# A change to a kernel

A Trainium2 kernel in Tile for eight cores. Each change is traced through the code before it is run; then its result is given, and at the end why.

## The inputs

From the reference program:

~~~python
D_MODEL = 1024
BATCH = 1
SEQ = 512
DEPTH = 2
CHUNK = 64
N_HEADS_DN = 8
HEAD_DIM_DN = 128
KEY_WIDTH = N_HEADS_DN * HEAD_DIM_DN
SHORT_CONV = 4
CONV_CH = D_MODEL
DW_WIDTH = 31
D_FF = 2816
IN_COLS = 4 * KEY_WIDTH + 2 * N_HEADS_DN + 2 * CONV_CH + 2 * D_MODEL
EPS = 1e-6
kernel_name = 'hybrid_gdn_conformer_macaron_trunk'
_drawn_inputs = setup_float32
def setup_float32(seed: int = 0) -> dict:
    key = jax.random.key(0)
    ks = jax.random.split(key, 24)
    def nrm(k, shape, scale):
        return jax.random.normal(k, shape, jnp.float32) * scale
    def gain(k, shape):
        return 1.0 + 0.02 * jax.random.normal(k, shape, jnp.float32)
    dt = jnp.exp(jax.random.uniform(ks[9], (DEPTH, N_HEADS_DN), jnp.float32,
                                    minval=float(np.log(1e-3)), maxval=float(np.log(1e-1))))
    return {
        'x': nrm(ks[0], (BATCH, SEQ, D_MODEL), 1.0),
        'ffn1_norm': gain(ks[1], (DEPTH, D_MODEL)),
        'ffn1_w_gate': nrm(ks[2], (DEPTH, D_MODEL, D_FF), D_MODEL ** -0.5),
        'ffn1_w_up': nrm(ks[3], (DEPTH, D_MODEL, D_FF), D_MODEL ** -0.5),
        'ffn1_w_down': nrm(ks[4], (DEPTH, D_FF, D_MODEL), D_FF ** -0.5),
        'mix_norm': gain(ks[5], (DEPTH, D_MODEL)),
        'w_in': nrm(ks[6], (DEPTH, D_MODEL, IN_COLS), D_MODEL ** -0.5),
        'qkv_conv_w': nrm(ks[7], (DEPTH, SHORT_CONV, 3 * KEY_WIDTH), SHORT_CONV ** -0.5),
        'a_log': jnp.log(jax.random.uniform(ks[8], (DEPTH, N_HEADS_DN), jnp.float32,
                                            minval=1.0, maxval=16.0)),
        'dt_bias': dt + jnp.log(-jnp.expm1(-dt)),
        'head_norm': gain(ks[10], (DEPTH, HEAD_DIM_DN)),
        'w_a_out': nrm(ks[11], (DEPTH, KEY_WIDTH, D_MODEL), KEY_WIDTH ** -0.5),
        'dw_conv_w': nrm(ks[12], (DEPTH, DW_WIDTH, CONV_CH), DW_WIDTH ** -0.5),
        'dw_conv_b': nrm(ks[13], (DEPTH, CONV_CH), 0.02),
        'conv_norm': gain(ks[14], (DEPTH, CONV_CH)),
        'w_b_out': nrm(ks[15], (DEPTH, CONV_CH, D_MODEL), CONV_CH ** -0.5),
        'w_o': nrm(ks[16], (DEPTH, D_MODEL, D_MODEL), D_MODEL ** -0.5),
        'ffn2_norm': gain(ks[17], (DEPTH, D_MODEL)),
        'ffn2_w_gate': nrm(ks[18], (DEPTH, D_MODEL, D_FF), D_MODEL ** -0.5),
        'ffn2_w_up': nrm(ks[19], (DEPTH, D_MODEL, D_FF), D_MODEL ** -0.5),
        'ffn2_w_down': nrm(ks[20], (DEPTH, D_FF, D_MODEL), D_FF ** -0.5),
        'final_norm': gain(ks[21], (D_MODEL,)),
    }
def setup_float32(seed=0):
    import zlib
    import numpy as np
    out = dict(_drawn_inputs(seed))
    spreads = {}
    factors = {'ffn1_norm': 4.189,
     'mix_norm': 3.152,
     'head_norm': 24.451,
     'dw_conv_b': 11.435,
     'conv_norm': 36.358,
     'ffn2_norm': 15.62,
     'final_norm': 20.375}
    for name, (base, spread) in spreads.items():
        noise = np.random.default_rng([zlib.crc32(name.encode()), seed]).standard_normal(out[name].shape)
        drawn = base * np.exp(spread * noise) if base else spread * noise
        out[name] = __import__('jax').numpy.asarray(drawn.astype(out[name].dtype))
    for name, factor in factors.items():
        out[name] = (out[name] * factor).astype(out[name].dtype)
    return out
def setup_inputs():
    return {k: jnp.asarray(v).astype(jnp.bfloat16) for k, v in setup_float32(0).items()}
~~~

## The kernel

This version passes the check below. Parts that the changes do not touch are left out, as marked.

~~~python
import collections
import heapq
import random
import einops
import ml_dtypes
import numpy as np
from concourse import bass, mybir
BF = mybir.dt.bfloat16
F32 = mybir.dt.float32
FR = mybir.dt.float32r
I32 = mybir.dt.int32
ACT = mybir.ActivationFunctionType
OP = mybir.AluOpType
GROUPS = [list(range(8))]
EPS = 1e-6
D = 1024
NL = 2
NB = 4
TB = 128
TO = TB // 8
FF = 352
FT = [(0, 128), (128, 128), (256, 96)]
NLEV = 7
VT = 4
PSB = 8
LAT = {("PE", "ACT"): 0.21, ("PE", "DVE"): 0.21, ("DVE", "PE"): 0.2, ("ACT", "PE"): 0.22, ("POOL", "PE"): 0.25,
       ("DVE", "ACT"): 0.15, ("DVE", "DVE"): 0.135, ("ACT", "DVE"): 0.17, ("ACT", "ACT"): 0.15, ("POOL", "DVE"): 0.1,
       ("POOL", "ACT"): 0.1, ("POOL", "POOL"): 0.11, ("DVE", "POOL"): 0.17, ("ACT", "POOL"): 0.19}
TICK = 3.41333
TICK0 = -1.69
SERVES = {"Exp": (0,), "Tanh": (0, 18), "Silu": (18,), "Softplus": (24,)}
LOAD = 1.29
CORES = ("core_a", "core_b", "hbm")
# ... lines 34 to 49 left out
class _Ref:
    def __init__(self, tile, ops, arr, plo, phi, fshape=None):
        self.tile, self.ops, self.arr, self.plo, self.phi = tile, ops, arr, plo, phi
        self.fshape = fshape
    def _with(self, op, arr, plo=None, phi=None):
        return _Ref(self.tile, self.ops + (op,), arr, self.plo if plo is None else plo, self.phi if phi is None else phi)
    def __getitem__(self, idx):
        if not isinstance(idx, tuple):
            idx = (idx,)
        lo, hi = self.plo, self.phi
        p = idx[0]
        if isinstance(p, slice):
            a, b, _ = p.indices(hi - lo)
            lo, hi = lo + a, lo + b
        arr = self.arr[(slice(None),) + tuple(idx[1:])]
        return self._with(lambda x: x[idx], arr, lo, hi)
    def rearrange(self, pat, **kw):
        return self._with(lambda x: x.rearrange(pat, **kw), einops.rearrange(self.arr, pat, **kw))
    def unsqueeze(self, i):
        return self._with(lambda x: x.unsqueeze(i), np.expand_dims(self.arr, i))
    def to_broadcast(self, shape):
        return self._with(lambda x: x.to_broadcast(shape), np.broadcast_to(self.arr, (1,) + tuple(shape[1:])))
    def bitcast(self, dt):
        return self._with(lambda x: x.bitcast(dt), self.arr)
    @property
    def n(self):
        return int(self.arr.size)
    def mask(self):
        m = np.zeros(self.tile.n, np.uint8)
        m[self.arr.ravel()] = 1
        return int.from_bytes(np.packbits(m).tobytes(), "big")
    def get(self):
        x = self.tile.get()
        for op in self.ops:
            x = op(x)
        return x
class _Tile(_Ref):
    def __init__(self, pool, shape, dt, name, tag=None, bufs=1, psum=False):
        n = int(np.prod(shape[1:]))
        self.n_, self.dt, self.psum, self.pool = n, dt, psum, pool
        self.shape, self.name, self.tag, self.bufs = shape, name, tag, bufs
        self.real, self.hist, self.users, self.left = None, [], set(), 0
        self.alive = False
        super().__init__(self, (), np.arange(n).reshape([1] + list(shape[1:])), 0, shape[0])
    @property
    def n(self):
        return self.n_
    def get(self):
        if self.real is None:
            kw = dict(name=self.name)
            if self.tag:
                kw.update(tag=self.tag)
                if self.bufs:
                    kw.update(bufs=self.bufs)
            self.real = self.pool.tile(self.shape, self.dt, **kw)
        return self.real
class _Op:
    def __init__(self, eng, emit, dur, lat):
        self.eng, self.emits, self.dur, self.lat = eng, [emit], dur, lat
        self.preds, self.succs, self.dma = {}, [], 0.0
        self.inst, self.tiles, self.prio, self.start, self.fin = None, set(), 0.0, 0.0, 0.0
        self.blk, self.manual, self.alt = 0, [], None
        self.cols, self.key, self.func = 0, None, None
class _Recorder:
    ENGS = ("PE", "DVE", "ACT", "POOL", "SP")
    def __init__(self, tc, nc):
        self.tc, self.nc, self.ops, self.open_mm = tc, nc, [], None
        self.blk, self.key = 0, None
    def touch(self, op, ref, write):
        t = ref.tile
        m = ref.mask()
        for (o, om, lo, hi, w) in t.hist:
            if o is not op and (write or w) and lo < ref.phi and ref.plo < hi and om & m:
                op.preds[o] = op.preds.get(o, False) or w
        if write:
            t.hist = [h for h in t.hist if not (h[1] | m == m and ref.plo <= h[2] and h[3] <= ref.phi)]
        t.hist.append((op, m, ref.plo, ref.phi, write))
        t.users.add(op)
        op.tiles.add(t)
    def add(self, eng, emit, dur, reads, writes, lat=0.1):
        op = _Op(eng, emit, dur, lat)
        op.blk, op.key = self.blk, self.key
        for r in reads:
            self.touch(op, r, False)
        for w in writes:
            self.touch(op, w, True)
        self.ops.append(op)
        return op
# ... lines 138 to 154 left out
    def call(self, eng, real, fn, args, kw):
        refs = [a for a in args if isinstance(a, _Ref)]
        out = kw.get("out", args[0] if args else None)
        writes = [out] if isinstance(out, _Ref) else []
        if isinstance(kw.get("accum_out"), _Ref):
            writes.append(kw["accum_out"])
        reads = [r for r in refs + [v for v in kw.values() if isinstance(v, _Ref)] if not any(r is w for w in writes)]
        def res(v):
            return v.get() if isinstance(v, _Ref) else v
        def emit():
            return getattr(real, fn)(*[res(a) for a in args], **{k: res(v) for k, v in kw.items()})
# ... lines 166 to 171 left out
        if eng == "PE":
# ... lines 173 to 176 left out
            grp = self.open_mm
            stop = kw.get("stop", True)
            if grp is not None and grp[1].tile is out.tile and grp[2] < 8:
                op = grp[0]
# ... lines 181 to 183 left out
                for r in reads:
                    self.touch(op, r, False)
                self.touch(op, out, True)
                grp[2] += 1
            else:
# ... lines 189 to 205 left out
        def get(v):
            return v.get() if isinstance(v, _Ref) else v
        def on_act():
            kw = {} if scale is None else {"scale": get(scale)}
            return nc.scalar.activation(out.get(), in_.get(), ACT.Copy, **kw)
        def on_dve():
            if scale is None:
                return nc.vector.tensor_copy(out.get(), in_.get())
            return nc.vector.tensor_scalar(out.get(), in_.get(), get(scale), None, op0=OP.mult)
# ... lines 215 to 224 left out
    def engine(self, eng, real):
        rec = self
        class E:
            def __getattr__(self, fn):
                return lambda *a, **kw: rec.call(eng, real, fn, a, kw)
        return E()
    def link(self):
        ops = self.ops
        for i, o in enumerate(ops):
            o.idx = i
            for p in o.preds:
                p.succs.append(o)
        for o in reversed(ops):
            o.path = max([s.path for s in o.succs], default=0.0) + (o.dur if not o.dma else o.dlat + o.dma + 0.35) + o.lat
    def schedule(self, weight):
# ... lines 240 to 259 left out
        def post(o):
            o.on = o.eng
            for e in (o.alt or (o.eng,)):
                ready[e].append(o)
# ... lines 264 to 267 left out
        def slots_ok(o):
            for t in o.tiles:
                if t.tag and not t.alive:
                    key = id(t.pool), t.tag
                    if free.setdefault(key, t.bufs or PSB) <= 0:
                        return False
                    if free[key] == 1:
# ... lines 275 to 277 left out
                        if q[0] is not t:
                            return False
            return True
        def bank_ok(o, e):
            for t in o.banks:
                if t.last and t.last[0] != e and t.last[1] + LAT.get((t.last[0], e), 0.2) > now + 1e-9:
                    return False
            return True
        while left:
            while done_q and done_q[0][0] <= now + 1e-9:
# ... lines 288 to 293 left out
            for e in self.ENGS:
# ... lines 295 to 315 left out
                for t in o.tiles:
                    if t.tag and not t.alive:
                        t.alive = True
                        free[id(t.pool), t.tag] -= 1
                if o.func and e == "ACT" and table not in SERVES[o.func]:
                    table = SERVES[o.func][0]
                    dur += LOAD
                if e == "PE":
                    todo, at = float(o.cols), now
                    while True:
                        while at >= tick + TICK - 1e-9:
                            full = cols >= 3060
# ... lines 328 to 352 left out
                left -= 1
                progress = True
                heapq.heappush(done_q, (o.fin, o.idx, o))
                for s in o.succs:
# ... lines 357 to 380 left out
    def best(self, trials):
# ... lines 382 to 385 left out
        for i in range(trials):
# ... lines 387 to 393 left out
            self.pen = pen = rng.choice((0.0, 1.0, 2.0, 4.0)) if i < trials // 2 else win[2][2]
            got = self.schedule(lambda o: lead * (NB - 1 - o.blk) + bias.get(o.key or "", 0.0))
            if self.debug:
                print(i, round(lead, 2), round(got[0], 2), round(win[0], 2))
# ... lines 398 to 400 left out
    def emit(self):
# ... lines 402 to 404 left out
        with self.tc.manual_schedule():
            for o, _, e in order:
# ... lines 407 to 411 left out
                for m in o.manual:
                    self.tc.add_manual_dep(o.inst.ins, m.inst.ins.name, mybir.DependencyInfo(mybir.DependencyClass.Sync, mybir.DependencyReason.DATA), reason="bulk load throttle")
def _tables():
# ... lines 415 to 420 left out
    for lev in range(NLEV):
# ... lines 422 to 425 left out
        masks.append(full.reshape(128, -1, 2, s)[:, :, 1].reshape(128, 64))
    ones = np.ones((128, 128), np.float32)
    small = np.concatenate([ident, ones] + masks + [np.tile(np.eye(TO, dtype=np.float32), (8, 64 // TO))], axis=1).astype(ml_dtypes.bfloat16)
    return np.concatenate([u, neg, pos, ident, ones], axis=1), small
def kernel(tc, ins, outs):
    nc = tc.nc
# ... lines 432 to 437 left out
    with contextlib.ExitStack() as st:
        def sb(name, bufs=1):
            return st.enter_context(tc.sbuf_pool(name=name, bufs=bufs))
        cp, wp, rp, kp = sb("const"), sb("weights"), sb("recv"), sb("work")
        psp = st.enter_context(tc.psum_pool(name="ps", bufs=8))
        _emit(tc, nc, ins, out, pid, tab, cp, wp, rp, kp, psp, nsem)
def _emit(tc, nc, ins, out, pid, tab, cp, wp, rp, kp, psp, nsem):
    rec = _Recorder(tc, nc)
    V, S, G, P, SP = (rec.engine(e, r) for e, r in (("DVE", nc.vector), ("ACT", nc.scalar), ("POOL", nc.gpsimd), ("PE", nc.tensor), ("SP", nc.sync)))
    def mm(shape, dt=F32):
        return _Tile(psp, shape, dt, "ps", "ps", None, True)
    gd = mm
    def wk(name, shape, dt=BF, bufs=4):
        return _Tile(kp, shape, dt, name, name, bufs)
    def act(o, i, f, **kw):
        return S.activation(o, i, f, **kw)
    def bc(ap, shape):
        return ap.to_broadcast(shape)
    xg = [[_Tile(rp, [128, 8, TO, 8], BF, f"xg{b}_{i}") for i in range(2)] for b in range(NB)]
    pr = [_Tile(rp, [128, 8, 8, TO], BF, f"pr{b}") for b in range(NB)]
    og = [_Tile(rp, [128, 8, TB], BF, f"og{b}") for b in range(NB)]
    cg = [_Tile(rp, [128, 8, 8, TO], BF, f"cg{b}") for b in range(NB)]
    ca = [_Tile(rp, [128, 8, TO], BF, f"ca{b}") for b in range(NB)]
    mgr = [_Tile(rp, [128, 8, TO], F32, f"mgr{b}") for b in range(NB)]
    shared = [t[:] for L in (*xg, pr, og, cg, ca, mgr) for t in L]
    shared = [t.get() for t in shared]
    with tc.collective(replica_groups=GROUPS, shared_outs=shared, sems=nsem) as cc:
        xin = ins["x"]
        tabs = _Tile(cp, [128, 5 * 128], F32, "tabs")
        tabs_b = _Tile(cp, [128, 6, 128], BF, "tabs_b")
        Ut, negm, posm, onesf = tabs[:, 0:128], tabs[:, 128:256], tabs[:, 256:384], tabs[:, 512:640]
        ident, ones, identf = tabs_b[:, 0, :], tabs_b[:, 1, :], tabs[:, 384:512]
        prow = _Tile(kp, [128, 2, 128], BF, "prow")
        V.memset(prow[:], 0.0)
        wz = _Tile(kp, [128, 512], BF, "wz")
        V.memset(wz[:], 0.0)
        pz = mm([128, 512])
        for i in range(8):
            rec.open_mm = None
            P.matmul(pz[:], wz[:, 0:128], wz[:], start=True, stop=True)
        warm = _Tile(kp, [128, 1], F32, "warm")
        V.memset(warm[:], 0.0)
        act(warm[:], warm[:], ACT.Exp)
        tb3 = tab[1][:, :].rearrange("p (a b) -> p a b", b=128)
        ldx = [_Tile(kp, [128, 1024], BF, "xnat", "fpt", 4) for b in range(NB)]
        def load_x(b):
            SP.dma_start(out=ldx[b][:], in_=xin[0, b * TB:(b + 1) * TB, :])
        load_x(0)
        SP.dma_start(out=tabs_b[:, 0:2, :], in_=tb3[:, 0:2, :])
        SP.dma_start(out=prow[0:16, 0, :], in_=ins["ffn1_norm"][:, :].flatten().rearrange("(a b) -> a b", b=128))
        bulk = []
        def ld(dst, src, throttle=True, depth=2, slow=1.0):
            o = SP.dma_start(out=dst, in_=src)
            o.dma *= slow
            if throttle and len(bulk) >= depth:
                o.preds[bulk[-depth]] = True
                o.manual.append(bulk[-depth])
            if throttle:
                bulk.append(o)
        wgu = {}
        wdn = {}
        def load_gu(l, w, th=True):
            t = _Tile(wp, [128, 2, 8, FF], BF, "wgu", "wgu", 2)
            for i, n in enumerate(("gate", "up")):
                src = ins[f"ffn{w}_w_{n}"][l].rearrange("(k p) f -> p k f", p=128)
                for h in range(2):
                    ld(t[:, i, 4 * h:4 * h + 4, :], src[:, 4 * h:4 * h + 4, :], th)
            wgu[l, w] = t
        def load_dn(l, w, th=True):
            t = _Tile(wp, [128, 3, 1024], BF, "wdn", "wdn", 2)
            src = ins[f"ffn{w}_w_down"][l]
            for k in range(2):
                ld(t[:, k, :], src[k * 128:k * 128 + 128, :], th)
            ld(t[0:96, 2, :], src[256:352, :], th)
            wdn[l, w] = t
        wgs = [_Tile(wp, [128, 8, 130], BF, f"wg{i}") for i in range(2)]
        win, wab, wya, wyb, wo = {}, {}, {}, {}, {}
        def load_mix1(l):
            t = _Tile(wp, [128, 7, 8, 128], BF, "win", "win", 1)
            t2 = wgs[l % 2]
            src = ins["w_in"][l].rearrange("(k p) f -> p k f", p=128)
            for j in range(2):
                SP.dma_start(out=t2[:, :, 128 + j:129 + j], in_=src[:, :, bass.ds(pid + 4096 + 8 * j, 1)]).dma = 0.45
            for seg in range(8):
                if seg == 4 and l == 0:
                    load_small()
                off = seg * 1024 if seg < 4 else 4112 + (seg - 4) * 1024
                for h in range(2):
                    dst = t2[:, 4 * h:4 * h + 4, 0:128] if seg == 3 else t[:, seg - (seg > 3), 4 * h:4 * h + 4, :]
                    ld(dst, src[:, 4 * h:4 * h + 4, bass.ds(pid * 128 + off, 128)], depth=3 if l == 0 else 2, slow=1.92)
            win[l], wab[l] = t, t2
        def load_mix2(l):
            ta = _Tile(wp, [128, 8, 128], BF, "wya", "wya", 1)
            tb = _Tile(wp, [128, 8, 128], BF, "wyb", "wyb", 1)
            to = _Tile(wp, [128, 8, 128], BF, "wo", "wo", 1)
            sb_, sa_ = (ins[n][l].rearrange("(k p) f -> p k f", p=128) for n in ("w_b_out", "w_a_out"))
            for h in range(2):
                ld(tb[:, 4 * h:4 * h + 4, :], sb_[:, 4 * h:4 * h + 4, :], depth=3 if l == 0 else 2, slow=1.92)
            for h in range(2):
                ld(ta[:, 4 * h:4 * h + 4, :], sa_[:, 4 * h:4 * h + 4, :], depth=3 if l == 0 else 2, slow=1.92)
            so = ins["w_o"][l].rearrange("(k p) f -> p k f", p=128)
            for h in range(2):
                ld(to[:, 4 * h:4 * h + 4, :], so[:, 4 * h:4 * h + 4, :], depth=3 if l == 0 else 2, slow=1.92)
            wya[l], wyb[l], wo[l] = ta, tb, to
        sel = tabs_b[:, 5, 64:64 + TO]
        def nmask(lev):
            return tabs_b[:, 2 + lev // 2, 64 * (lev % 2):64 * (lev % 2) + 64].rearrange("p (g s) -> p g s", s=1 << lev)
        load_gu(0, 1, False)
        load_x(1)
        load_dn(0, 1, False)
        xo_all = _Tile(wp, [TO, NB, 1024], BF, "xo", "ddw", 1)
        xo_nat = [xo_all[:, b, :] for b in range(NB)]
        SP.dma_start(out=tabs_b[:, 2:6, :], in_=tb3[:, 2:6, :])
        SP.dma_start(out=xo_all[:], in_=xin[0, :, :].rearrange("(b s) d -> s b d", s=TB)[bass.ds(pid * TO, TO), :, :])
        load_x(2)
        SP.dma_start(out=tabs[:], in_=tab[0][:, :])
        load_x(3)
        for i, n in enumerate(("mix_norm", "conv_norm", "ffn2_norm")):
            SP.dma_start(out=prow[16 + 16 * i:32 + 16 * i, 0, :], in_=ins[n][:, :].flatten().rearrange("(a b) -> a b", b=128))
        SP.dma_start(out=prow[64:72, 0, :], in_=ins["final_norm"][:].rearrange("(a b) -> a b", b=128))
        adb = _Tile(cp, [128, 2, 2], BF, "adb")
        def load_small():
            SP.dma_start(out=prow[0:62, 1, :], in_=ins["dw_conv_w"][:, :, :].flatten().rearrange("(a b) -> a b", b=128))
            SP.dma_start(out=prow[62:64, 1, :], in_=ins["dw_conv_b"][:, :])
            SP.dma_start(out=prow[64:66, 1, :], in_=ins["head_norm"][:, :])
            qcw = ins["qkv_conv_w"][:, :, :].rearrange("l t (s c) -> (l t) s c", c=1024)
            for i in range(3):
                SP.dma_start(out=prow[66 + 8 * i:74 + 8 * i, 1, :], in_=qcw[:, i, bass.ds(pid * 128, 128)])
            SP.dma_start(out=adb[:, 0, :], in_=ins["a_log"][:, :].flatten().partition_broadcast(128))
            SP.dma_start(out=adb[:, 1, :], in_=ins["dt_bias"][:, :].flatten().partition_broadcast(128))
        load_mix1(0)
        load_mix2(0)
        load_gu(0, 2)
        load_dn(0, 2)
        for l in range(1, NL):
            load_gu(l, 1)
            load_dn(l, 1)
            load_mix1(l)
            load_mix2(l)
            load_gu(l, 2)
            load_dn(l, 2)
        pcol = _Tile(cp, [128, 2, 128], F32, "pcol")
        def pcols(i, lo, hi):
            pt = gd([128, 128], BF)
            P.transpose(pt[:, lo:hi], prow[lo:hi, i, :], ident[lo:hi, lo:hi])
            V.tensor_copy(pcol[:, i, lo:hi], pt[:, lo:hi])
        def nw(kind, l):
            o = {"f1": 0, "mix": 16, "conv": 32, "f2": 48, "fin": 64}[kind] + 8 * l
            return pcol[:, 0, o:o + 8]
        def wb(kind, l, n):
            return bc(nw(kind, l).unsqueeze(2), [128, 8, n])
        dtb = _Tile(cp, [128, 2], F32, "dtb")
        negA = _Tile(cp, [128, 2], F32, "negA")
        hn2 = _Tile(cp, [128, 2], F32, "hn2")
        pcolh = _Tile(cp, [128, 62], F32, "pcolh")
        dwb2 = _Tile(cp, [128, 2], F32, "dwb2")
        mhalf = _Tile(cp, [128, TO], F32, "mhalf")
        V.memset(mhalf[:], -0.5)
        def params():
            pcols(0, 0, 72)
            pcols(1, 0, 90)
            V.tensor_copy(dtb[:], adb[:, 1, :])
            act(negA[:], adb[:, 0, :], ACT.Exp)
            V.tensor_scalar(negA[:], negA[:], -1.0, None, op0=OP.mult)
            V.tensor_scalar(dwb2[:], pcol[:, 1, 62:64], 2.0, None, op0=OP.mult)
            V.tensor_scalar(pcolh[:], pcol[:, 1, 0:62], 0.5, None, op0=OP.mult)
            V.tensor_scalar(hn2[:], pcol[:, 1, 64:66], 0.5, None, op0=OP.mult)
        diag_dw, diag_sc = {}, {}
        def build_diag(l):
            d = _Tile(wp, [128, 31 - VT, 128], BF, "ddw", "ddw", 1)
            s = _Tile(wp, [128, 3, 4, 128], BF, "dsc", "dsc", 1)
            for k in range(3):
                for t in range(4):
                    c = 66 + 8 * k + 4 * l + t
                    rec.flex(s[:, k, t, :], ident, pcol[:, 1, c:c + 1])
            for t in range(VT, 31):
                rec.flex(d[:, t - VT, :], ident, pcolh[:, 31 * l + t:31 * l + t + 1])
            diag_dw[l], diag_sc[l] = d, s
        xs = [_Tile(cp, [128, 8, TO], F32, f"xs{b}") for b in range(NB)]
        cq = [_Tile(cp, [128, 3, 3 + NB * TB], BF, "cq")] * NL
        cd = [_Tile(cp, [128, 30 + NB * TB], BF, "cd")] * NL
        for l in range(1):
            V.memset(cq[l][:, :, 0:3], 0.0)
            V.memset(cd[l][:, 0:30], 0.0)
        Sbf, S32 = {}, {}
        sems = list(cc.sems)
        nx = [0]
        def xch(dst, src, **kw):
            s = sems[nx[0]]
            nx[0] += 1
            def emit():
                d = dst.get()
                inc = cc.remote_dma_broadcast_einops(d, src.get(), remote_sem=s, **kw)
                cc.wait_inc(s, inc, acquire=[d])
            o = rec.add("POOL", emit, 0.06, [src], [dst], 0.4)
            o.dma, o.dlat = dst.n * 256 / 355e3, 0.35
        cur = {}
        gi = [0] * NB
        def rstd_from(ms, n):
            rs = wk("rstd", [128, TO], F32)
            G.tensor_tensor(rs[:, 0:n], ms, mhalf[:, 0:n], op=OP.pow)
            return rs
        sqs = [_Tile(kp, [128, 8, 128], BF, f"sqs{i}") for i in range(NB)]
        for i, t in enumerate(sqs):
            (V, G)[i % 2].memset(t[:], 0.0)
        def rstd_col(b, src):
            sq = sqs[b]
            V.tensor_tensor(sq[:, :, 0:TO], src, src, op=OP.mult)
            ps = gd([128, 1])
            for k in range(8):
                P.matmul(ps[:], sq[:, k, :], ones[:, 0:1], start=(k == 0), stop=(k == 7))
            ms = wk("nms", [128, 1], F32)
            V.tensor_scalar(ms[:], ps[:], 1.0 / D, EPS, op0=OP.mult, op1=OP.add)
            rs = wk("nrs", [128, 1], F32)
            G.tensor_tensor(rs[:], ms[:], mhalf[:, 0:1], op=OP.pow)
            return rs
        def ssum_bc(b, src):
            rs = rstd_col(b, src)
            dg = wk("ndg", [128, TO], FR)
            rec.flex(dg[:], identf[:, 0:TO], rs[:, 0:1])
            pb = gd([128, TO])
            P.matmul(pb[:], onesf.bitcast(FR), dg[:], start=True, stop=True)
            return pb
        def norm_own(b, kind, l):
            rs = ssum_bc(b, xs[b][:])
            xw = wk("nxw", [128, 8, TO], F32)
            G.tensor_tensor(xw[:], xs[b][:], wb(kind, l, TO), op=OP.mult)
            xn = wk("nxn", [128, TO, 8])
            V.tensor_tensor(xn[:].rearrange("p t k -> p k t"), xw[:], bc(rs[:].unsqueeze(1), [128, 8, TO]), op=OP.mult)
            return xn
        def gather_x(b, kind, l):
            xn = norm_own(b, kind, l)
            dst = xg[b][gi[b] % 2]
            gi[b] += 1
            xch(dst[:], xn[:], repeat="R p t k -> S p R t k")
            cur[b] = ("g", dst)
        def rhs(b, k):
            kind, t = cur[b]
            return t[:, :, :, k].rearrange("p a b -> p (a b)") if kind == "g" else t[:, k, :]
        def start(b):
            xt = cg[b][:].rearrange("p a b c -> p a (b c)")
            scr = xg[b][0][:].rearrange("p a b c -> p (a b c)")
            ss = wk("ss", [128, 2], F32)
            act(scr[:, 0:576], ldx[b][:, 0:576], ACT.Square, accum_out=ss[:, 0:1])
            V.scalar_tensor_tensor(scr[:, 576:1024], ldx[b][:, 576:1024], 1.0, ldx[b][:, 576:1024], op0=OP.mult, op1=OP.mult, accum_out=ss[:, 1:2])
            ms = wk("ms0", [128, 1], F32)
            V.tensor_scalar(ms[:], ss[:, 0:1], 1.0 / D, EPS, op0=OP.mult, op1=OP.add)
            V.scalar_tensor_tensor(ms[:], ss[:, 1:2], 1.0 / D, ms[:], op0=OP.mult, op1=OP.add)
            rs = rstd_from(ms[:], 1)
            xn = og[b][:].rearrange("p a b -> p (a b)")
            V.tensor_scalar(xn[:], ldx[b][:], rs[:, 0:1], None, op0=OP.mult)
            if b == 0:
                w0 = _Tile(kp, [128, 8], F32, "w0")
                pw = gd([128, 8], BF)
                P.transpose(pw[:], prow[0:8, 0, :], ident[0:8, 0:8])
                V.tensor_copy(w0[:], pw[:])
                W0.append(w0)
            w0 = W0[0]
            for lo, hi in ((0, 5), (5, 8)):
                pt = mm([128, hi - lo, 128], BF)
                for k in range(lo, hi):
                    P.transpose(pt[:, k - lo, :], xn[:, k * 128:(k + 1) * 128], ident)
                if lo == 0:
                    V.tensor_tensor(xt[:, lo:hi, :], pt[:], bc(w0[:, lo:hi].unsqueeze(2), [128, hi - lo, 128]), op=OP.mult)
                else:
                    for k in range(lo, hi):
                        rec.flex(xt[:, k, :], pt[:, k - lo, :], w0[:, k:k + 1], only="ACT")
            cur[b] = ("l", xt)
        W0 = []
        def own(b):
            pt = gd([128, 8, TO], BF)
            for k in range(8):
                P.transpose(pt[:, k, :], xo_nat[b][:, k * 128:(k + 1) * 128], tabs_b[0:TO, 0, 0:TO])
            V.tensor_copy(xs[b][:], pt[:])
        def ffn(b, l, w):
            W, Wd = wgu[l, w], wdn[l, w]
            h = wk("h", [128, 3, TB])
            pt2 = mm([128, 2, 96])
            for k in range(8):
                P.matmul(pt2[:], rhs(b, k), W[:, :, k, 256:352], start=(k == 0), stop=(k == 7))
            t = wk("ft1", [128, 96], F32, bufs=3)
            act(t[:], pt2[:, 0, :], ACT.Tanh, scale=0.5)
            p = wk("fp1", [128, 96], F32, bufs=2)
            V.scalar_tensor_tensor(p[:], t[:], 1.0, pt2[:, 0, :], op0=OP.add, op1=OP.mult)
            ht = wk("fh1", [128, 96])
            V.tensor_tensor(ht[:], p[:], pt2[:, 1, :], op=OP.mult)
            ps = mm([128, 4, TB])
            for i in range(2):
                for j in range(2):
                    for k in range(8):
                        P.matmul(ps[:, 2 * i + j, :], W[:, i, k, j * 128:j * 128 + 128], rhs(b, k), start=(k == 0), stop=(k == 7))
            t = wk("ft2", [128, 2, TB], F32, bufs=3)
            act(t[:], ps[:, 0:2, :], ACT.Tanh, scale=0.5)
            p = wk("fp2", [128, 2, TB], F32, bufs=2)
            V.scalar_tensor_tensor(p[:], t[:], 1.0, ps[:, 0:2, :], op0=OP.add, op1=OP.mult)
            V.tensor_tensor(h[:, 0:2, :], p[:], ps[:, 2:4, :], op=OP.mult)
            pth = gd([96, 128], BF)
            P.transpose(pth[:], ht[:], ident)
            rec.flex(h[0:96, 2, :], pth[:])
            pt = wk("fpt", [128, 1024])
            for mp in range(2):
                ps = mm([128, 512])
                for kk, (o, n) in enumerate(FT):
                    P.matmul(ps[:], h[0:n, kk, :], Wd[0:n, kk, 512 * mp:512 * mp + 512], start=(kk == 0), stop=(kk == 2))
                rec.flex(pt[:, 512 * mp:512 * mp + 512], ps[:])
            pn = pr[b][:].rearrange("p a b c -> p (a b c)")
            xch(pn, pt[:], rearrange="R (S t) f -> S (R t) f")
            ps = gd([128, 8, TO])
            for k in range(8):
                P.matmul(ps[:, k, :], pn[:, 128 * k:128 * k + 128], sel, start=True, stop=True)
            V.scalar_tensor_tensor(xs[b][:], ps[:], 0.25, xs[b][:], op0=OP.mult, op1=OP.add)
        M = {}
        def m_proj(b, l):
            m = M[b] = {}
            W = win[l]
            off = b * TB
            def projn(s0, n):
                ps = mm([128, n, TB])
                for j in range(n):
                    for k in range(8):
                        P.matmul(ps[:, j, :], W[:, s0 + j, k, :], rhs(b, k), start=(k == 0), stop=(k == 7))
                return ps
            ps = projn(0, 3)
            rec.flex(cq[l][:, :, 3 + off:3 + off + TB], ps[:])
            pab = gd([128, 130])
            for k in range(8):
                P.matmul(pab[:], rhs(b, k), wab[l][:, k, :], start=(k == 0), stop=(k == 7))
            m["ab"] = pab[:, 128:130]
            t = wk("gt", [128, 128], F32, bufs=2)
            act(t[:], pab[:, 0:128], ACT.Tanh, scale=0.5)
            sg = wk("sg", [128, 128])
            V.scalar_tensor_tensor(sg[:], t[:], 1.0, pab[:, 0:128], op0=OP.add, op1=OP.mult)
            m["sg"] = sg
            ps = projn(3, 4)
            t = wk("tg", [128, 3, TB])
            act(t[:], ps[:, 1:4, :], ACT.Tanh, scale=0.5)
            V.scalar_tensor_tensor(cd[l][:, 30 + off:30 + off + TB], t[:, 0, :], 1.0, ps[:, 0, :], op0=OP.add, op1=OP.mult)
            m["tg"] = t
        def m_conv(b, l):
            off = b * TB
            qkv = wk("qkv", [128, 3, TB])
            ps = mm([128, 3, TB])
            for i in range(3):
                for t in range(4):
                    P.matmul(ps[:, i, :], diag_sc[l][:, i, t, :], cq[l][:, i, off + t:off + t + TB], start=(t == 0), stop=(t == 3))
            th = wk("sct", [128, 3, TB], F32, bufs=2)
            act(th[:], ps[:], ACT.Tanh, scale=0.5)
            V.scalar_tensor_tensor(qkv[:], th[:], 1.0, ps[:], op0=OP.add, op1=OP.mult)
            M[b]["qkv"] = qkv
        def m_dw(b, l):
            off = b * TB
            w = pcol[:, 1, 31 * l:31 * l + 31]
            def tap(t):
                return cd[l][:, off + t:off + t + TB]
            acc = wk("dacc", [128, TB], F32, bufs=3)
            V.tensor_scalar(acc[:], tap(0), w[:, 0:1], dwb2[:, l:l + 1], op0=OP.mult, op1=OP.add)
            for t in range(1, VT):
                V.scalar_tensor_tensor(acc[:], tap(t), w[:, t:t + 1], acc[:], op0=OP.mult, op1=OP.add)
            ps = mm([128, TB])
            for t in range(VT, 31):
                P.matmul(ps[:], diag_dw[l][:, t - VT, :], tap(t), start=(t == VT), stop=(t == 30))
            cr = wk("cr", [128, TB])
            V.scalar_tensor_tensor(cr[:], acc[:], 0.5, ps[:], op0=OP.mult, op1=OP.add)
            xch(ca[b][:], cr[:], rearrange="R p (S t) -> S p R t")
        def m_cn(b, l):
            rs = ssum_bc(b, ca[b][:])
            cw = wk("cw", [128, 8, TO], F32, bufs=2)
            G.tensor_tensor(cw[:], ca[b][:], wb("conv", l, TO), op=OP.mult)
            cn = wk("cn", [128, 8, TO], F32, bufs=2)
            V.tensor_tensor(cn[:], cw[:], bc(rs[:].unsqueeze(1), [128, 8, TO]), op=OP.mult)
            th = wk("cth", [128, 8, TO], F32, bufs=2)
            act(th[:], cn[:], ACT.Tanh, scale=0.5)
            cs = wk("cs", [128, 8, TO])
            V.scalar_tensor_tensor(cs[:], th[:], 1.0, cn[:], op0=OP.add, op1=OP.mult)
            xch(cg[b][:], cs[:], repeat="R p k t -> S p R k t")
        def m_gate(b, l):
            m = M[b]
            ab = m["ab"]
            beta = wk("beta", [128, 1], F32)
            act(beta[:], ab[:, 1:2], ACT.Tanh, scale=0.5)
            g = wk("g", [128, 1], F32)
            act(g[:], ab[:, 0:1], ACT.Softplus, bias=dtb[:, l:l + 1])
            gr = wk("gr", [128, 2], FR)
            V.tensor_scalar(gr[:], bc(g[:], [128, 2]), negA[:, l:l + 1], None, op0=OP.mult)
            V.tensor_scalar(beta[:], beta[:], 0.5, 0.5, op0=OP.mult, op1=OP.add)
            pg = gd([128, 2])
            P.matmul(pg[:], Ut.bitcast(FR), gr[:], start=True, stop=True)
            gcc = wk("gcc", [128, 1], F32)
            V.tensor_copy(gcc[:], pg[:, 0:1])
            gB = wk("gB", [128, 128], FR, bufs=2)
            V.tensor_scalar(gB[:], onesf, gr[:, 0:1].bitcast(F32), None, op0=OP.mult)
            pr_ = gd([128, 128])
            P.matmul(pr_[:], gB[:], Ut.bitcast(FR), start=True, stop=True)
            d1 = wk("d1", [128, 128], F32, bufs=2)
            d2 = wk("d2", [128, 128], F32, bufs=2)
            V.scalar_tensor_tensor(d2[:], pr_[:], gcc[:, 0:1], posm, op0=OP.subtract, op1=OP.add)
            V.scalar_tensor_tensor(d1[:], pr_[:], gcc[:, 0:1], negm, op0=OP.subtract, op1=OP.add)
            dec = wk("dec", [128, 128])
            act(dec[:], d2[:], ACT.Exp, scale=-1.0)
            decT = wk("decT", [128, 128])
            act(decT[:], d1[:], ACT.Exp)
            eg = wk("eg", [128, 128], F32)
            act(eg[:], pr_[:], ACT.Exp)
            s4 = wk("s4", [128, 1], F32)
            V.tensor_tensor(s4[:], pr_[:, 127:128], gcc[:], op=OP.subtract)
            act(s4[:], s4[:], ACT.Exp)
            egc = wk("egc", [128, 1], F32)
            act(egc[:], gcc[:], ACT.Exp)
            m.update(beta=beta, decT=decT, dec=dec, eg=eg, s4=s4, egc=egc)
        def m_prep(b, l):
            m = M[b]
            qkv = m["qkv"]
            kT = qkv[:, 1, :]
            nk, nv = gd([128, 128], BF), gd([128, 128], BF)
            P.transpose(nk[:], kT, ident)
            P.transpose(nv[:], qkv[:, 2, :], ident)
            scr = wk("scrk", [128, 128], bufs=2)
            ssk = wk("ssk", [128, 1], F32)
            act(scr[:], nk[:], ACT.Square, accum_out=ssk[:])
            V.tensor_scalar(ssk[:], ssk[:], 4e-6, None, op0=OP.add)
            rk = rstd_from(ssk[:], 1)
# ... lines 859 to 864 left out
            V.tensor_scalar(s2[:], s2[:], 0.5, None, op0=OP.mult)
            pk = gd([128, 128])
            P.matmul(pk[:], kT, kT, start=True, stop=True)
            Mx = wk("Mx", [128, 128])
            V.scalar_tensor_tensor(Mx[:], pk[:], s1[:, 0:1], m["dec"][:], op0=OP.mult, op1=OP.mult)
# ... lines 870 to 874 left out
            rec.flex(vb[:], nv[:], s2[:, 0:1])
            pa = gd([128, 128])
            P.matmul(pa[:], kT, qkv[:, 0, :], start=True, stop=True)
            att = wk("att", [128, 128])
            V.tensor_tensor(att[:], pa[:], m["decT"][:], op=OP.mult)
            q2 = wk("q2", [128, TB], bufs=2)
            G.tensor_tensor(q2[:], qkv[:, 0, :], qkv[:, 0, :], op=OP.mult)
            pq = gd([128, 1])
            P.matmul(pq[:], q2[:], ones[:, 0:1], start=True, stop=True)
            eq = wk("eq", [128, 1], F32)
            V.tensor_scalar(eq[:], pq[:], EPS * 128.0, 4e-6 * EPS * 128.0, op0=OP.mult, op1=OP.add)
            qd = wk("qd", [128, 128])
            G.tensor_tensor(qd[:], qkv[:, 0, :], m["eg"][:], op=OP.mult)
            m.update(kbg=kbg, kd=kd, vb=vb, Mx=Mx, att=att, qd=qd, eq=eq)
        def m_inv(b, l):
            m = M[b]
            Mx = m["Mx"]
            TT = wk("TT", [128, 128])
            rec.flex(TT[:], ident)
            T = None
            for lev in range(NLEV):
                n = 1 << lev
                def half(t):
                    return t.rearrange("p (g h s) -> p g h s", h=2, s=n)[:, :, 1, :]
                Y = wk("Y", [128, 64 // n, n])
                pY = gd([128, 64 // n, n])
                P.matmul(pY[:], Mx[:], half(TT[:]), start=True, stop=True)
                V.tensor_tensor(Y[:], pY[:], nmask(lev), op=OP.mult)
                if lev == 0:
                    V.tensor_tensor(half(TT[:]), Y[:], half(TT[:]), op=OP.add)
                else:
                    pTT = gd([128, 64 // n, n])
                    P.matmul(pTT[:], T[:], Y[:], start=True, stop=True)
                    V.tensor_tensor(half(TT[:]), pTT[:], half(TT[:]), op=OP.add)
                if lev < NLEV - 1:
                    pT = gd([128, 128], BF)
                    P.transpose(pT[:], TT[:], ident)
                    T = wk("T", [128, 128])
                    rec.flex(T[:], pT[:])
            m["TT"] = TT
            pW = gd([128, 128])
            P.matmul(pW[:], m["kbg"][:], TT[:], start=True, stop=True)
            nw_ = wk("nw", [128, 128])
            rec.flex(nw_[:], pW[:], -1.0)
            m["nw"] = nw_
        def m_rec(b, l):
            m = M[b]
            oT = wk("oT", [128, TB])
            first, last = b == 0, b == NB - 1
            pv = gd([128, 128])
            P.matmul(pv[:], m["TT"][:], m["vb"][:], start=True, stop=first)
            if not first:
                P.matmul(pv[:], m["nw"][:], Sbf[l][:], start=False, stop=True)
            vp = wk("vp", [128, 128])
            rec.flex(vp[:], pv[:])
            po = gd([128, 128])
            if not first:
                P.matmul(po[:], m["qd"][:], Sbf[l][:], start=True, stop=False)
            P.matmul(po[:], m["att"][:], vp[:], start=first, stop=True)
            if not last:
                pS = gd([128, 128])
                P.matmul(pS[:], m["kd"][:], vp[:], start=True, stop=True)
                nb = wk("Sbf", [128, 128], bufs=3)
                nf = wk("S32", [128, 128], F32, bufs=3)
                if first:
                    rec.flex(nb[:], pS[:])
# ... lines 941 to 945 left out
                Sbf[l], S32[l] = nb, nf
            scr = wk("scro", [128, 128], bufs=2)
            so = wk("so", [128, 1], F32)
            act(scr[:], po[:], ACT.Square, accum_out=so[:])
            V.scalar_tensor_tensor(so[:], so[:], 1.0 / 128, m["eq"][:, 0:1], op0=OP.mult, op1=OP.add)
            rs = rstd_from(so[:], 1)
            on = wk("on", [128, 128])
            V.scalar_tensor_tensor(on[:], po[:], rs[:, 0:1], m["sg"][:], op0=OP.mult, op1=OP.mult)
            pt = gd([128, 128], BF)
            P.transpose(pt[:], on[:], ident)
            rec.flex(oT[:], pt[:], hn2[:, l:l + 1])
            xch(og[b][:], oT[:], repeat="R p f -> S p R f")
        def m_yb(b, l):
            m = M[b]
            ps = mm([128, TB])
            for k in range(8):
                P.matmul(ps[:], wyb[l][:, k, :], cg[b][:, :, k, :], start=(k == 0), stop=(k == 7))
            mb = wk("mb", [128, TB])
            V.scalar_tensor_tensor(mb[:], m["tg"][:, 2, :], 1.0, ps[:], op0=OP.add, op1=OP.mult)
            m["mb"] = mb
        def m_ya(b, l):
            m = M[b]
            ps = mm([128, TB])
            for k in range(8):
                P.matmul(ps[:], wya[l][:, k, :], og[b][:, k, :], start=(k == 0), stop=(k == 7))
            ma = wk("ma", [128, TB])
            V.scalar_tensor_tensor(ma[:], m["tg"][:, 1, :], 1.0, ps[:], op0=OP.add, op1=OP.mult)
            mg = wk("mg", [128, TB])
            V.scalar_tensor_tensor(mg[:], m["mb"][:], 0.5, ma[:], op0=OP.mult, op1=OP.add)
            xch(pr[b][:].rearrange("p a b c -> p a (b c)"), mg[:], repeat="R p f -> S p R f")
        def m_out(b, l):
            ps = mm([128, TB])
            mga = pr[b][:].rearrange("p a b c -> p a (b c)")
            for k in range(8):
                P.matmul(ps[:], wo[l][:, k, :], mga[:, k, :], start=(k == 0), stop=(k == 7))
            ob = wk("ob", [128, TB], F32, bufs=2)
            rec.flex(ob[:], ps[:], 0.5)
            xch(mgr[b][:], ob[:], rearrange="R p (S t) -> S p R t")
            V.tensor_tensor(xs[b][:], xs[b][:], mgr[b][:], op=OP.add)
        def final(b):
            xw = wk("xwf", [128, 8, TO], bufs=2)
            V.tensor_tensor(xw[:], xs[b][:], wb("fin", 0, TO), op=OP.mult)
            rs = rstd_col(b, xs[b][:])
            fs = _Tile(kp, [TO, 8, 128], BF, "fs", "fpt", 4)
            for h in range(2):
                pt = gd([TO, 4, 128], BF)
                for k in range(4):
                    P.transpose(pt[:, k, :], xw[:, 4 * h + k, :], ident)
# ... lines 994 to 998 left out
        def at(name, fn, b, l, *a):
            rec.blk, rec.key = b, f"{name}{b}{l}"
            fn(b, *a)
        B = range(NB)
        for b in B:
            at("start", start, b, 0)
            if b == 0:
                rec.blk = NB - 1
                params()
        for b in B:
            at("own", own, b, 0)
        for l in range(NL):
            for b in B:
                at("ffn1", ffn, b, l, l, 1)
                at("gx", gather_x, b, l, "mix", l)
            rec.blk, rec.key = NB - 1, f"diag{l}"
            build_diag(l)
            for b in B:
# ... lines 1017 to 1036 left out
~~~

## The check

Each version is built for the chip and then run in the instruction-level simulator with its race detector on. The run must end, and the outputs must be finite and agree with the reference within bounds. A version can fail by a data race, a semaphore race, a deadlock, NaN or inf, wrong values, a read of memory that it has not written, or a refusal by the build. The simulator fills memory that was never written with NaN and refuses most reads of bytes that still belong to an earlier tile. Tile gives a tile its slot at its first write; tiles of one tag take their slots in the order in which the code first writes them, while other ready work may be reordered; a deadlock over slots is found when the kernel is built.

## Change 1, to the kernel above

~~~diff
--- before.py
+++ after.py
@@ -637,17 +637,16 @@
             rs = wk("rstd", [128, TO], F32)
             G.tensor_tensor(rs[:, 0:n], ms, mhalf[:, 0:n], op=OP.pow)
             return rs
-        sqs = [_Tile(kp, [128, 8, 128], BF, f"sqs{i}") for i in range(NB)]
-        for i, t in enumerate(sqs):
-            (V, G)[i % 2].memset(t[:], 0.0)
+        identD = _Tile(cp, [128, TO], F32, "identD")
+        V.tensor_scalar(identD[:], identf[:, 0:TO], 1.0 / D, None, op0=OP.mult)
         def rstd_col(b, src):
-            sq = sqs[b]
-            V.tensor_tensor(sq[:, :, 0:TO], src, src, op=OP.mult)
-            ps = gd([128, 1])
-            for k in range(8):
-                P.matmul(ps[:], sq[:, k, :], ones[:, 0:1], start=(k == 0), stop=(k == 7))
+            sq = wk("sq", [128, 8, TO])
+            V.tensor_tensor(sq[:], src, src, op=OP.mult)
+            ps = gd([128, 8, TO])
+            P.matmul(ps[:], ones, sq[:], start=True, stop=True)
             ms = wk("nms", [128, 1], F32)
-            V.tensor_scalar(ms[:], ps[:], 1.0 / D, EPS, op0=OP.mult, op1=OP.add)
+            junk = wk("nj", [128, 8, TO], bufs=2)
+            V.scalar_tensor_tensor(junk[:], ps[:], EPS * D / 8, bc(identD[:].unsqueeze(1), [128, 8, TO]), op0=OP.add, op1=OP.mult, accum_out=ms[:])
             rs = wk("nrs", [128, 1], F32)
             G.tensor_tensor(rs[:], ms[:], mhalf[:, 0:1], op=OP.pow)
             return rs
~~~

### Trace

1. The diff, in order.
 - The four tiles `sqs0..3` ([128, 8, 128] BF, 2048 bytes per partition each, pool `kp`) and their four memsets on V and G are removed.
 - `identD` is added: [128, TO] F32, 64 bytes, pool `cp`, written once on V from `identf[:, 0:TO]` times 1/D.
 - `sq` becomes a rotating tile of tag "sq", [128, 8, 16] BF, 256 bytes, 4 slots, written in full.
 - `ps` grows from [128, 1] to [128, 8, 16] F32, 512 bytes, still one bank of tag "ps". Eight matmuls with N = 1 become one with N = 128, with `ones` as the stationary operand.
 - `tensor_scalar` to `ms` is replaced by `scalar_tensor_tensor` with `accum_out=ms[:]` and a discarded output `junk`, tag "nj", 2 slots, 256 bytes each.
 - The `pow` into `rs` and the return are unchanged. No semaphore is touched.

2. `identD`: is its source loaded before it is read? The source is `identf = tabs[:, 384:512]`. The write is `SP.dma_start(out=tabs[:], in_=tab[0][:, :])`, which is recorded before `load_mix1(0)` and so well before the new `V.tensor_scalar(identD[:], ...)`. `touch` gives the new op a dependency on that DMA, and the builder generates the wait for the real tile. Columns 384..399 lie inside the load, so the read is ordered and initialised.

3. `sq`: could stale data or an unwritten part be read? `V.tensor_tensor(sq[:], src, src, op=OP.mult)` writes all 8 × 16 columns on 128 partitions. The matmul reads exactly that extent. The old zero padding in columns 16..127 existed only because `sq[:, k, :]` was a 128-column stationary operand; nothing reads those columns now. No unwritten byte is read.

4. The matmul: `P.matmul(ps[:], ones, sq[:], start=True, stop=True)`. `ones` is `tabs_b[:, 1, :]`, [128, 128] BF; `sq` is BF, K = 128, N = 128. The output is 128 fp32 columns, 512 bytes, inside a 2 KiB bank. With all-ones weights, ps[m, k, t] = sum over p of sq[p, k, t] for every m in 0..127: every partition holds the same sums. For m = 0, k = 0, t = 0 that is the partial sum of block 0 of token 0. It is a single start and stop group in a fresh tile, so no accumulation state is inherited.

5. The operands of the reduction: `V.scalar_tensor_tensor(junk[:], ps[:], EPS * D / 8, bc(identD...), op0=OP.add, op1=OP.mult, accum_out=ms[:])`. Only `ps` is in PSUM; `identD` is in SBUF with a step-0 broadcast over k. The Trainium skill's PSUM page allows a VectorE instruction at most one tensor input from PSUM, and this has one. `junk` is BF in SBUF and `ms` is F32, the same dtype pairing as `start`, where `scr` is BF and `ss` is F32 with op1 mult. There `ss` is used as a sum, so the accumulator adds over the free dimension. `call` lists `accum_out` among the writes, so the later read of `ms` on G depends on it. The operand forms are accepted on the printed evidence.

6. The values on the token partitions. `identD[p, t]` is 1/1024 where p = t and 0 elsewhere, given that `identf` is the identity. `_tables` is partly left out, but `identf` is named as the identity and the final concatenation `[u, neg, pos, ident, ones]` puts `ident` at columns 384..511; `rec.flex(dg[:], identf[:, 0:TO], rs[:, 0:1])` needs the diagonal. On partition 0, the accumulated sum is over k of (ps[0, k, 0] + 1e-6 · 128) / 1024 = mean square + 8 · 128e-6 / 1024 = mean square + 1e-6. On partition 7, t = 7 is selected; on partition 15, t = 15. This equals the old `ms`, EPS included. The rows that carry tokens are right.

7. What do partitions 16..127 receive? `ms` and `rs` are [128, 1], and nothing cuts them to 16 rows. In the passing code, row 16 of `ps` is the sum over the zero padding, 0, and `V.tensor_scalar(ms[:], ps[:], 1.0 / D, EPS, ...)` gives 1e-6; `pow` −0.5 gives 1000, finite. In the changed code, row 16 of `identD` is `identf[16, 0:16]` / 1024, sixteen zeros. EPS is added by op0 before the multiply, so every product is (finite + 1.28e-4) · 0 = 0, and the sum over 128 columns is 0. Row 64 and row 127 behave alike. `ms` is exactly 0 on 112 partitions.

8. The next line: `G.tensor_tensor(rs[:], ms[:], mhalf[:, 0:1], op=OP.pow)`, with `mhalf` −0.5 on all 128 partitions. 0 to the power −0.5 is inf, so `rs[16..127]` = inf. Is the inf masked later?

9. The consumer `ssum_bc`: `rec.flex(dg[:], identf[:, 0:TO], rs[:, 0:1])`. Its printed branches are a Copy activation with scale, or `tensor_scalar` with mult; either multiplies. On partition 16 the sixteen entries of `identf` are 0, so each product is 0 · inf = NaN. On partition 0 the entry t = 0 is finite. Formerly row 16 gave 0 · 1000 = 0, which is why the diagonal was clean. `P.matmul(pb[:], onesf.bitcast(FR), dg[:], ...)` sums over all 128 partitions, 112 of which are NaN, so all 128 × 16 values of `pb` are NaN.

10. Reach. `norm_own` multiplies by `rs` from `ssum_bc`, so `xn` is NaN in full, and `gather_x` broadcasts it for "mix" in layer 0, block 0. `m_cn` goes through the same path. `final` calls `rstd_col` directly; how it uses `rs` is left out, but `xs[b]` is already NaN there. There is no branch around this: it happens at the first `gather_x` on every schedule.

11. Remaining places. Removing the memsets removes no separate wait, since the dependencies were tile-based. Space falls: 8192 bytes go, and about 1600 come. "nj" with two slots: `junk` has one writer and no reader, so its slot is freed after that one instruction, which closes any slot cycle. "sq" is freed after the matmul, and no later `sq` is needed to finish an earlier one. Whether tag "sq" also occurs in the left-out lines is not shown.

12. Weighing. Build, ordering and slots show no fault in the printed lines. The certain fault is the lost EPS floor on partitions 16..127: zero into `pow` −0.5 gives inf, then NaN in `dg`, and the ones matmul spreads it to every token. The forecast is inf or NaN on the way, met at the first `rstd_col`.

Verdict before the run: it produces NaN or inf (chance of passing: 3 in 100).

### Result

The version produced NaN or inf.

~~~text
concourse.bass_interp.WorkerFailure: Worker process crashed during simulation: 1 (exit code 1), 2 (exit code 1), 3 (exit code 1), 4 (exit code 1), 5 (exit code 1), 6 (exit code 1), 7 (exit code 1), 8 (exit code 1)
Worker 1 raised bass_rust.NonfiniteError: nrs_586 has 112 nonfinite elements, 87.5%
(The other workers' errors are in this exception's `raised`, and on stderr.)
~~~

## Trying a fix

Steps 7 and 8 found it: worker 1's `nrs_586` is the `rs` tile of `rstd_col`. Its 112 nonfinite elements, 87.5% of 128, are partitions 16..127, where the zero `identD` rows erase EPS before `pow`. EPS must be added after the masked sum.

~~~diff
--- before.py
+++ after.py
@@ -647,5 +647,6 @@
             ms = wk("nms", [128, 1], F32)
             junk = wk("nj", [128, 8, TO], bufs=2)
-            V.scalar_tensor_tensor(junk[:], ps[:], EPS * D / 8, bc(identD[:].unsqueeze(1), [128, 8, TO]), op0=OP.add, op1=OP.mult, accum_out=ms[:])
+            V.scalar_tensor_tensor(junk[:], ps[:], 1.0, bc(identD[:].unsqueeze(1), [128, 8, TO]), op0=OP.mult, op1=OP.mult, accum_out=ms[:])
+            V.tensor_scalar(ms[:], ms[:], EPS, None, op0=OP.add)
             rs = wk("nrs", [128, 1], F32)
             G.tensor_tensor(rs[:], ms[:], mhalf[:, 0:1], op=OP.pow)
~~~

Partitions 0..15 get mean square + 1e-6, and partitions 16..127 get 0 + 1e-6, so `pow` gives 1000 there and `dg` gets 0 · 1000 = 0, as in the passing kernel. One in-place V instruction is added, the form already used on `ssk`, with no new tile or bytes. The remaining risk is a fault behind the early stop: the altered schedule, or the left-out lines of `final`. Both are small. Chance of passing: 90 in 100.

The patched version passed the check.

The pass confirms the cause and clears the schedule and the left-out lines of `final` for this check; the patched version was not run on a chip. The patch cures the fault: every partition of `ms` again holds at least 1e-6 before `pow`. It gives up one part of the change, the folding of EPS into the reduction, for one more V instruction; the single N = 128 matmul and the smaller `sq` stay.

## Why change 1 failed

The rule is arithmetic in the code: a term added by `op0=OP.add` is lost where `op1=OP.mult` multiplies by zero, and 0 to the power -0.5 is not finite. Before the change, `tensor_scalar` added EPS after the reduction on every row, padding rows included. On a chip with the same arithmetic the output would be harmed as well (not run), through `dg` and the `onesf` matmul.

The trace in hindsight. The forecast was right, and steps 7 and 8 decided it; both hold.

Step 9 rested in part on `flex`, which is printed only partly; its two printed branches both multiply. Step 6 rested on the partly printed `_tables`, though the concatenation order is printed. The NaN spread of steps 9 and 10 was not reached by the run, which stopped at `nrs`. The failing run got past the `op0=OP.add` form of the reduction to reach `pow`. The patched version settles the doubts about the tags "sq" and "nj" and the slots, since it keeps them. The trace named no second fault, and none showed after the repair.

To carry over. When a reduction is rewritten as a masked sum, check whether EPS is added before or after the mask, and compute the value on rows that the mask zeroes. Follow those rows into `pow` and into any matmul that sums over all partitions.
